# A change to a kernel

A Trainium2 kernel in raw Bass. Each change is traced through the code before it is run; then its result is given, and at the end why.

## The inputs

From the reference program:

~~~python
D_MODEL = 1024
BATCH = 1
SEQ = 256
DEPTH = 2
N_A_LAYERS = max(1, DEPTH // 2)
N_B_LAYERS = DEPTH - N_A_LAYERS
DIFF_HEADS = 8
DIFF_QK_DIM = 64
DIFF_V_DIM = 2 * DIFF_QK_DIM
T5_BUCKETS = 32
T5_MAX_DISTANCE = 128
MLA_HEADS = 16
MLA_QK_NOPE = 128
MLA_QK_ROPE = 64
MLA_V_DIM = 128
MLA_Q_LORA = 512
MLA_KV_LORA = 256
ROPE_BASE = 10000.0
D_FF = 2816
CONV_WIDTH = 3
PLE_DIM = 256
Q_BLOCK = 128
RMS_EPS = 1e-6
NEG_INF = -1e30
POS_OFFSET_MAX = 1024
GRID_W = 64
CTX_LEN = 256
N_MIXERS = 2
HEAD_DIM = 64
NORM_EPS = 1e-6
ATTN_SCALE = HEAD_DIM ** -0.5
A_HEADS = 16
A_KV_HEADS = 4
A_GROUP = A_HEADS // A_KV_HEADS
A_WIDTH = A_HEADS * HEAD_DIM
A_KV_WIDTH = A_KV_HEADS * HEAD_DIM
A_IN = 2 * A_WIDTH + 2 * A_KV_WIDTH
ROPE_THETA = 10000.0
ROPE_AXIS_DIM = HEAD_DIM // 2
ROPE_HALF = ROPE_AXIS_DIM // 2
B_HEADS = 16
B_WIDTH = B_HEADS * HEAD_DIM
B_IN = 4 * B_WIDTH
WIN_R = 8
WIN_C = 16
N_A_LAYERS_2 = (DEPTH + N_MIXERS - 1) // N_MIXERS
N_B_LAYERS_2 = DEPTH // N_MIXERS
def setup_inputs(seed=0):
    out = dict(first_inputs(seed))
    for name, value in second_inputs(seed + 1).items():
        if name != "x":
            out[name + "_2"] = value
    return out
def setup_inputs(seed=0):
    import zlib
    import numpy as np
    out = dict(_drawn_inputs(seed))
    spreads = {}
    factors = {'a_lam_k1': 8.0,
     'a_lam_q2': 8.0,
     'kv_norm': 4.726,
     'ckv_norm': 4.801,
     'k_nope_norm': 8.0,
     'k_pe_norm': 8.0,
     'b_cq_norm': 8.0,
     'b_q_nope_norm': 8.0,
     'b_q_pe_norm': 8.0,
     'ffn_conv_b': 3.682,
     'ple_norm': 6.194,
     'ctx_2': 4.431,
     'norm_g_2': 8.0,
     'b_mod_2': 8.0,
     'a_q_norm_g_2': 8.0,
     'a_k_norm_g_2': 8.0,
     'b_rpb_2': 64.0,
     'final_norm_g_2': 7.911}
    for name, (base, spread) in spreads.items():
        noise = np.random.default_rng([zlib.crc32(name.encode()), seed]).standard_normal(out[name].shape)
        drawn = base * np.exp(spread * noise) if base else spread * noise
        out[name] = __import__('jax').numpy.asarray(drawn.astype(out[name].dtype))
    for name, factor in factors.items():
        out[name] = (out[name] * factor).astype(out[name].dtype)
    return out
~~~

## The kernel

This version passes the check below. Parts that the changes do not touch are left out, as marked.

~~~python
import math
from contextlib import ExitStack
import numpy as np
import concourse.bass as bass
from concourse import mybir
F32 = mybir.dt.float32
F32R = mybir.dt.float32r
BF16 = mybir.dt.bfloat16
I32 = mybir.dt.int32
ACT = mybir.ActivationFunctionType
ALU = mybir.AluOpType
AX = mybir.AxisListType.X
P = 128
T = 256
D = 1024
KD = D // P
FF = 2816
FT = FF // P
PT = 8
# ... lines 20 to 66 left out
CC = {}
_n = 0
for _name, _m in CCOLS:
    CC[_name] = _n
    _n += _m
# ... lines 72 to 78 stand in the diff
    _p += _m
    TEND.append(_p)
    TBLK.append(_b)
    TVAL.append(_v)
    if _name == "ukv":
# ... lines 84 to 86 left out
TBLOCKS, TVALS = _b, _v
WIDE = [("q", 0, START["a_q"] + 4), ("q", 1, START["a_q"] + 8), ("kv", 0, START["a_kv"] + 4)]
TDIM = {"dq": 512, "uqp": 64, "uqn": 128, "ukn": 128}
AT_UNITS = {"l0": 16, "l1": 16, "a": 32, "b": 16}
AT_JOBS = {"l0": 8, "l1": 8, "a": 16, "b": 8}
# ... lines 92 to 110 left out
def program(nc, x_tok, wst, wmod, vec, cst, x_t, ctx_t, p_t, pos, pos4, tab, rpb, lam4, grow, y_t):
    with ExitStack() as ctx:
        def sb(name, shape, dt=F32):
            return ctx.enter_context(nc.sbuf_tensor(name, shape, dt))
        def sem(name):
            return ctx.enter_context(nc.semaphore(name))
# ... lines 117 to 123 left out
        B = sb("B", [P, 8192])
        V = sb("V", [P, NV])
        C = sb("C", [P, NC])
# ... lines 127 to 141 left out
        QT = mv[:, 0:4096].rearrange("p (n t) -> p n t", t=T)
        QP = mv[:, 4096:6144].rearrange("p (n t) -> p n t", t=T)
        KN = mv[:, 6144:10240].rearrange("p (n t) -> p n t", t=T)
        VA = mv[:, 10240:14336].rearrange("p (n c) -> p n c", n=2)
        KP = B[:, 7936:8192]
# ... lines 147 to 152 left out
        POSI, POSF, ANG, TURN, RED = (mv[:, 10240 + T * i:10240 + T * (i + 1)] for i in range(5))
        KEYI, KEYF, TKEY = (mv[:, 12160 + 64 * i:12224 + 64 * i] for i in range(3))
        TAB = mv[:, 12352:12352 + 21]
# ... lines 156 to 159 left out
        LAMV, LAMP = mv[:, 11776:12032], mv[:, 12032:12160]
# ... lines 161 to 194 left out
        CAUSAL = C[:, CC["causal"]:CC["causal"] + P]
# ... lines 196 to 229 left out
        def bc(ap, n):
            return ap.unsqueeze(1).broadcast_to([P, n, ap.shape[1]])
        G = [ctx.enter_context(nc.psum_tensor(f"G{i}", [P, 512], F32)) for i in range(2)]
        AA = ctx.enter_context(nc.psum_tensor("A", [P, 2048], F32))
        RO = ctx.enter_context(nc.psum_tensor("R", [P, 1024], F32))
        A = [AA[:, 512 * i:512 * i + 512] for i in range(4)]
        R, O = RO[:, 0:512], RO[:, 512:1024]
        ST = [R, O]
# ... lines 238 to 240 left out
        in_vec, in_cst, in_x, in_cx, in_tab, in_p, in_nb, in_lam = (
            sem("in_vec"), sem("in_cst"), sem("in_x"), sem("in_cx"), sem("in_tab"), sem("in_p"), sem("in_nb"),
            sem("in_lam"))
        x_hi, x_lo, x_full = sem("x_hi"), sem("x_lo"), sem("x_full")
        h_upd = sem("h_upd")
        tm_mm, tm_sq, tm_ss, tm_rt, tm_rc, tm_ap, tm_tr, tm_ev, tm_xl, tm_v, in_row = (
            sem("tm_mm"), sem("tm_sq"), sem("tm_ss"), sem("tm_rt"), sem("tm_rc"), sem("tm_ap"), sem("tm_tr"),
            sem("tm_ev"), sem("tm_xl"), sem("tm_v"), sem("in_row"))
# ... lines 249 to 252 left out
        rp_mm, rp_a, rp_b, rp_ok = sem("rp_mm"), sem("rp_a"), sem("rp_b"), sem("rp_ok")
        at_s, at_b, at_mx, at_ex, at_rc, at_lm, at_pa, at_p, at_t, at_tc, at_pv, at_g, at_oh, at_o = (
# ... lines 255 to 279 left out
        RSW = {}
# ... lines 281 to 291 left out
        RP = {"l1_kpe": 0, "l1_uqp": 1, "a_q": 9, "a_k": 17}
# ... lines 293 to 297 left out
        def _(sp):
# ... lines 299 to 324 left out
        def _(pe):
            mm = nc.tensor.matmul
# ... lines 327 to 363 left out
            def row_stats(name, out=R, part=None, halves=False):
                n0, m, _ = RSW[name]
# ... lines 366 to 380 left out
            def col_stats(name, out, squares):
                n0, m, _ = RSW[name]
                for i in range(m):
                    pe.wait_ge(row_sq, n0 + i + 1)
                    for j in range(2):
                        for tt in range(2):
                            k = mm(out[:, 2 * tt:2 * tt + 2], squares[i][:, j * T + tt * P:j * T + tt * P + P],
                                   ONES[:, 0:2], start=(i == 0 and j == 0 and tt == 0), stop=(i == m - 1 and j == 1),
                                   skip_group_check=True)
# ... lines 390 to 396 stand in the diff
                    pe.wait_ge(tm_ap, TBLK[u - 2] + 2)
                for k in range(kt):
                    p = TEND[u] - panels + k // per
# ... lines 400 to 403 left out
                    for tt in range(2):
                        m = mm3(outs[tt][:, 0:width], XH[:, x + k, tt * P:(tt + 1) * P], XL[:, x + k, tt * P:(tt + 1) * P],
# ... lines 406 to 412 left out
            def token_turn(u):
                for tt in range(2):
                    b = TBLK[u] + tt
                    pe.wait_ge(tm_ap, b + 1)
                    if u:
                        pe.wait_ge(tm_ev, b - 1)
# ... lines 419 to 444 left out
            def head_stat(c, ones):
# ... lines 446 to 448 left out
                mm(A[c % 2][:, :], ones, HSQ[:, c % 2, :], start=True, stop=True,
                   skip_group_check=True).then_inc(hn_mm, 1)
# ... lines 451 to 454 left out
            def head_unit(tag, order, width, ready):
                kt = max(k for _, k in order) + 1
                done = 0
                for n, (c, k) in enumerate(order):
                    i = c * kt + k
                    pe.wait_ge(w_hi, START[tag] + i // PT + 1)
                    pe.wait_ge(w_lo, START[tag] + i // PT + 1)
                    ready(k)
                    wh, wl = wtile((START[tag] + i // PT) % SPL, i % PT)
                    dst = A[c][:, 0:width]
                    if width == 2 * T:
                        dst = dst.rearrange("p (a t) -> p a t", a=2)
                        xk, xr = X2H[:, k, :, :], X2L[:, k, :, :]
                    else:
                        xk, xr = XH[:, k, :], XL[:, k, :]
                    m = mm3(dst, wh, wl, xk, xr, k == 0, k == kt - 1)
                    left = [c2 * kt + k2 for c2, k2 in order[n + 1:]] + [len(order)]
                    now = min(left) // PT
                    if now > done:
                        m.then_inc(w_used, now - done)
                        done = now
                    yield
# ... lines 477 to 479 left out
            def attention(s, scores, value, filler=0, behind=None, meanwhile=(0, 0), first=0, last=None, ready=()):
                units = attn_units(s)
                width = 1 if s == "l0" else 2
                for n in range(first, len(units) + 3 if last is None else last):
                    if behind is not None and n > len(units):
                        advance(behind, meanwhile[n - len(units) - 1])
                    if n < len(units):
                        a = AU0[s] + n
                        if a >= 2:
                            pe.wait_ge(at_ex, 2 * (a - 1))
                        scores(A[2 * (a % 2):2 * (a % 2) + 2], units[n]).then_inc(at_s, 1)
                    if n < len(units) + 2:
                        fill(filler)
                    def turn():
                        if 2 <= n <= len(units) + 1:
                            nk = units[n - 2][2]
                            a = AU0[s] + n - 2
                            for u, copied in ready:
                                if n - 2 == u:
                                    pe.wait_ge(tm_v, copied)
                            pe.wait_ge(at_p, a + 1)
                            if a >= 1:
                                pe.wait_ge(at_tc, a)
                            for c in range(width):
                                for k in range(nk):
                                    m = nc.tensor.transpose(ST[c][:, k * P:(k + 1) * P],
                                                            PRB[a % 3][:, c, k * P:(k + 1) * P], IDT)
                            m.then_inc(at_t, 1)
                    def values():
                        if n >= 3 and units[n - 3][4]:
                            p, qt, nk, job, last = units[n - 3]
                            pe.wait_ge(at_tc, AU0[s] + n - 2)
                            j = AJ0[s] + job
                            if j >= 2:
                                pe.wait_ge(at_g, j - 1)
                            value(G[j % 2], att(s, j), units[n - 3]).then_inc(at_pv, 1)
                    if s == "a":
                        turn()
                        values()
                    else:
                        values()
                        turn()
            def distances(c):
# ... lines 523 to 532 left out
                for j in range(16):
                    for i in range(3):
                        mm(near[:, 16 * j:16 * j + 16], STEP[c][:, j * T:j * T + P],
                           TABB[:, i, 0:2, :].rearrange("p g h -> p (g h)"), start=(i == 0), stop=(i == 2),
                           skip_group_check=True)
                    for i in range(3):
                        m = mm(far[:, 32 * j:32 * j + 32], STEP[c][:, j * T + P:(j + 1) * T],
                               TABB[:, i, :, :].rearrange("p g h -> p (g h)"), start=(i == 0), stop=(i == 2),
                               skip_group_check=True)
                m.then_inc(t_mm, 1)
            def first_unit(u, at4):
                name, g, end = FIRST[u]
                outs = G if u % 2 == 0 else ST
# ... lines 546 to 562 left out
            def first_turn(u):
                outs = G if u % 2 == 0 else ST
# ... lines 565 to 603 left out
            def ffn(layer):
# ... lines 605 to 620 left out
                def down(par, pslot, ready, p, first, last):
                    take(p)
                    pe.wait_ge(f_h, ready)
# ... lines 624 to 658 left out
                        row_stats(b)
            ffn(0)
            ple(0)
# ... lines 662 to 668 stand in the diff
                elif name == "ckv":
                    token_unit(u, 8, 320, 3, XS["l1"], lambda: token_turn(0))
                elif name in ("uqp", "uqn"):
# ... lines 672 to 676 left out
                if u >= 2 and TOKEN[u - 1][0] != "ukv":
# ... lines 678 to 680 left out
                elif u == 4:
                    pe.wait_ge(m_ok, 2)
                if 4 <= u <= 8:
# ... lines 684 to 712 stand in the diff
                gemm_unit(U0["l1_o"] + u, START["l1_o"] + 4 * u, 0, 16, 0, 2)
                if u == 2:
                    row_stats("ac", R[:, T:2 * T])
            ffn(1)
            ple(1)
            def gemm_wide(tag, n, fresh=None, u0=0):
                for u in range(u0, n):
                    gemm_unit(U0[tag] + u, START[tag] + u, 0, KD, 0, 1, 512, X2H, X2L, fresh if u == 0 else None)
                    yield u
            sets = [A, [G[0][:, :], G[1][:, :], R, O], A]
# ... lines 723 to 756 left out
            def wide_turn(u):
                n = 2 if WIDE[u][0] == "kv" else 4
                for tt in range(4):
                    pe.wait_ge(tm_ap, TBLOCKS + 4 * u + tt + 1)
                    if n == 2:
                        pe.wait_ge(tm_v, TVALS + tt + 1)
                    for i in range(n):
                        m = nc.tensor.transpose(sets[u][tt][:, i * P:(i + 1) * P], TOKA[:, tt, i * P:(i + 1) * P], IDT)
                    m.then_inc(tm_tr, 1)
            def wide_rotate(u, banks):
                pe.wait_ge(tm_ev, TBLOCKS + 4 * u + 4)
                for i, bank_of in enumerate(banks):
                    src = Q2[:, 4 * u + i, 0:T] if u < 2 else K2[:, i, 0:T]
                    mm(bank_of[:, 0:T], ROT2, src, start=True, stop=True, skip_group_check=True).then_inc(rp_mm, 1)
# ... lines 771 to 774 left out
            wide_unit(1, None, lambda: wide_turn(0), lambda: wide_rotate(0, sets[0]))
            pe.wait_ge(tm_ev, TBLOCKS + 4)
            pe.wait_ge(rp_a, RP["a_q"] + 4)
# ... lines 778 to 788 stand in the diff
                for c in range(2):
                    m = mm(out[c][:, 0:nk * P], Q2[64 * c:64 * c + 64, t, qt * P:(qt + 1) * P],
                           K2[64 * c:64 * c + 64, t // 4, k0:512], start=True, stop=True, skip_group_check=True)
                return m
            def value_a(out, pt, unit):
                t, qt, nk, *_ = unit
                for k in range(nk):
                    for c in range(2):
                        kv = 2 * (t // 4) + c
# ... lines 798 to 809 stand in the diff
            row_stats("b")
            fill(MODS * KD - fills[0])
            for u in range(4):
                gemm_unit(U0["b_q"] + u, START["b_q"] + 2 * u, 0, KD, 0, 2, fresh=XS["b"] if u == 0 else None)
                if u == 0:
                    row_stats("bc", O)
                elif u == 1:
                    pe.wait_ge(m_y, 4)
                    for q in range(4):
                        m = nc.tensor.transpose(A[1][:, 32 * q:32 * q + 32], YG[:, q * P:(q + 1) * P], IDT[0:32, 0:32])
# ... lines 820 to 845 left out
            def value_b(out, pt, unit):
                t = unit[0]
                for k in range(4):
                    for c in range(2):
                        hd = 2 * t + c
# ... lines 851 to 853 left out
            def first_scores():
                pe.wait_ge(tm_v, TVALS + 8)
# ... lines 856 to 860 left out
            first_o = head_unit("b_o", [(c, k) for c in range(2) for k in range(7)] + [(0, 7), (1, 7)], T, lambda k: pe.wait_ge(at_o, AT_JOBS["a"] + k + 1))
# ... lines 862 to 877 left out
        def _(dv):
# ... lines 879 to 889 left out
            def ahead(p):
                while nxt[0] < min(p + SPL, NPAN):
                    split_lo(nxt[0], nxt[0] % SPL, nxt[0] % RAWS)
                    nxt[0] += 1
# ... lines 894 to 920 left out
            def rope(r, sin, src):
                dv.wait_ge(rp_mm, r + 1)
                if r >= 2:
                    dv.wait_ge(rp_ok, r - 1)
                v.tensor_tensor(ATP[:, r % 2, 0:T], src[:, 0:T], sin, ALU.mult).then_inc(rp_a, 1)
            biased = [0]
            def scaled(s, n):
                units = attn_units(s)
                nk = units[n - 1][2]
                a = AU0[s] + n - 1
                sm, rc = small(92, a, 2), small(98, a, 2)
                dv.wait_ge(at_ex, 2 * (a + 1))
                v.reciprocal(rc, sm).then_inc(at_rc, 1)
                dv.wait_ge(at_rc, a + 1)
                if s == "l0":
                    p0, p1 = PRB[a % 3][:, 0, 0:nk * P], PRB[a % 3][:, 1, 0:nk * P]
                    v.tensor_scalar(p1, p1, rc[:, 1:2], LAM, ALU.mult, ALU.mult).then_inc(at_lm, 1)
                    dv.wait_ge(at_lm, a + 1)
                    v.scalar_tensor_tensor(p0, p0, rc[:, 0:1], p1, ALU.mult, ALU.add).then_inc(at_p, 1)
                else:
                    for c in range(2):
                        pr = PRB[a % 3][:, c, 0:nk * P]
                        i = v.tensor_scalar(pr, pr, rc[:, c:c + 1], None, ALU.mult)
                        i.then_inc(at_p if c else at_pa, 1)
            def attention(s, bias, take_out=None, first=0, last=None, done=0):
                units = attn_units(s)
                for n in range(first, len(units) + 4 if last is None else last):
                    if n < len(units):
                        a = AU0[s] + n
                        sc = lanes(a, units[n][2])
                        dv.wait_ge(at_s, a + 1)
                        b = bias(sc, units[n])
                        if b is not None:
                            biased[0] += 1
                            b.then_inc(at_b, 1)
                            dv.wait_ge(at_b, biased[0])
                        v.tensor_reduce(small(80, a, 2), sc, AX, ALU.max, negate=True).then_inc(at_mx, 1)
                    if max(1, done + 1) <= n <= len(units):
                        scaled(s, n)
                    if take_out is not None and n >= 4 and units[n - 4][4]:
                        un = units[n - 4]
                        j = AJ0[s] + un[3]
                        dv.wait_ge(at_pv, j + 1)
                        take_out(un, G[j % 2], j)
            def no_bias(sc, un):
                return None
            v.memset(SC[:, :, :], 0.0).then_inc(m_zero, 1)
            v.memset(EPSC, EPS).then_inc(small_ok, 1)
            split_lo(0, 0, 0)
# ... lines 970 to 975 stand in the diff
            link(v.tensor_scalar(TKEY, KEYF, THR, None, ALU.add))
            link(v.tensor_tensor(TD, TAB3, PREV3, ALU.subtract))
            for i in range(3):
                link(v.tensor_copy(THI, TD))
                link(v.tensor_tensor(TABB[:, i, :, :], THI.unsqueeze(1).broadcast_to([P, 4, 8]),
                                     OWN.unsqueeze(2).broadcast_to([P, 4, 8]), ALU.mult))
                if i < 2:
# ... lines 983 to 989 stand in the diff
                    j = made[0]
                    st = v.tensor_scalar(STEP[0][:, j * T:(j + 1) * T], POSF, TKEY[:, j:j + 1], None, ALU.is_ge)
# ... lines 992 to 1012 left out
            def products_of_lambda():
                dv.wait_ge(in_lam, 16)
                link(v.tensor_tensor(LAMP, LAMV[:, 0:128], LAMV[:, 128:256], ALU.mult))
                v.tensor_reduce(SM[:, 4:6], LAMP.rearrange("p (a c) -> p a c", a=2), AX, ALU.add).then_inc(l_dve, 1)
            dv.wait_ge(q_gain, 4)
            def masked_biases(c):
# ... lines 1019 to 1021 left out
                v.tensor_tensor(TBQ[:, 0, :, :, at], near[:, 0:T].rearrange("p (k g h) -> p h g k", g=2, h=8),
                                CAUSAL4[:, 2:4, at].unsqueeze(1).broadcast_to([P, 8, 2, 16]), ALU.add).then_inc(t_near, 1)
                v.tensor_tensor(TBF[:, :, :, at], far[:, :].rearrange("p (k g h) -> p h g k", g=4, h=8),
                                CAUSAL4[:, :, at].unsqueeze(1).broadcast_to([P, 8, 4, 16]), ALU.add).then_inc(t_far, 1)
            for u, (name, g, end) in enumerate(FIRST):
                outs = G if u % 2 == 0 else ST
# ... lines 1028 to 1048 left out
                if name != "v":
# ... lines 1050 to 1054 left out
                    for tt in range(2):
                        b = 2 * u + tt
                        sc = token_scale(b, 8)
# ... lines 1058 to 1131 left out
            def ffn(layer):
# ... lines 1133 to 1169 left out
                for b in range(4):
                    used(p0 + 66)
                    v.tensor_tensor(H[:, 2 * b:2 * b + 2, :], H[:, 2 * b:2 * b + 2, :],
                                    A[b][:, :].rearrange("p (a t) -> p a t", a=2), ALU.add).then_inc(h_upd, 1)
                ahead(p0 + 66)
            def ple(layer):
# ... lines 1176 to 1181 left out
                for u in range(5):
# ... lines 1183 to 1190 left out
                    if u:
                        dv.wait_ge(p_m, 4 * layer + u)
                        v.tensor_tensor(flat2(H, u - 1), flat2(H, u - 1), PG[:, (u - 1) % 2, :],
                                        ALU.add).then_inc(h_upd, 1)
# ... lines 1195 to 1202 left out
            def modulated(layer, r, src, ks):
# ... lines 1204 to 1206 left out
                for k in ks:
                    xn[0] += 1
                    dv.wait_ge(x_hi, xn[0])
                    v.scalar_tensor_tensor(XL[:, 8 * r + k, :], XT[r][:, k, :], MD[:, layer, r, k:k + 1],
                                           XH[:, 8 * r + k, :].bitcast(F32), ALU.add, ALU.subtract).then_inc(x_lo, 1)
# ... lines 1212 to 1215 left out
            def token_rest(u):
                at, n = (0, 4) if u == 0 else (4, 2)
                for tt in range(2):
                    b = TBLK[u] + tt
                    dv.wait_ge(tm_ev, b + 1)
# ... lines 1221 to 1226 stand in the diff
                    ahead(START["l1_dq"] + 1)
                    dv.wait_ge(row_rt, RSW["l1"][2] + 1)
                    v.reciprocal(RCOL[:, :], RCOL[:, :]).then_inc(row_ok, 1)
                    dv.wait_ge(row_ok, RSW["l1"][2] + 1)
                    dv.wait_ge(in_row, 16)
                elif u == 1:
# ... lines 1233 to 1238 stand in the diff
                heads = {"dq": 1, "ckv": 2, "uqp": 8}.get(name, 4)
                if u >= 2:
                    for tt in range(2):
                        b = TBLK[u] + tt
                        dv.wait_ge(tm_sq, b + 1)
                        v.tensor_reduce(token_sum(b, heads), SQB[:, tt, :].rearrange("p (h d) -> p h d", h=heads), AX,
                                        ALU.add).then_inc(tm_ss, 1)
                if u == 2:
                    token_rest(1)
                elif u == 3:
                    modulators(1, O, [(0, 0, 2), (1, 2, 4)])
                for tt in range(2):
                    b = TBLK[u] + tt
                    sc = token_scale(b, heads)
                    dv.wait_ge(tm_rt, b + 1)
                    v.reciprocal(sc, sc).then_inc(tm_rc, 1)
# ... lines 1255 to 1262 left out
                    elif name == "ckv":
                        link(v.scalar_tensor_tensor(TOK[:, tt, 0:256], outs[tt][:, 0:256], sc[:, 0:1], GROW[:, 512:768],
                                                    ALU.mult, ALU.mult))
                        v.tensor_scalar(TOK[:, tt, 256:384].rearrange("p (a c) -> p a c", a=2), bc(outs[tt][:, 256:320], 2),
                                        sc[:, 1:2], None, ALU.mult).then_inc(tm_ap, 1)
                    else:
                        v.tensor_tensor(TOK[:, tt, :].rearrange("p (h d) -> p h d", h=heads),
                                        outs[tt].rearrange("p (h d) -> p h d", h=heads),
                                        sc.unsqueeze(2).broadcast_to([P, heads, 512 // heads]), ALU.mult).then_inc(tm_ap, 1)
                if 4 <= u <= 8:
                    if u == 4:
                        dv.wait_ge(r_sin, 2)
# ... lines 1275 to 1287 stand in the diff
            row_factor("a", 0)
            modulated(0, 0, H, range(KD))
            modulators(2, O, [(1, 0, 3)])
            sets = [A, [G[0][:, :], G[1][:, :], R, O], A]
            def wide_rope(u):
                banks = ST if u == 2 else sets[u]
                for i in range(len(banks)):
                    rope(RP["a_q"] + 4 * u + i, SIN2, banks[i])
            for u, (name, g, end) in enumerate(WIDE):
# ... lines 1297 to 1300 left out
                def summed(tt):
                    b = 4 * u + tt
                    dv.wait_ge(tm_sq, TBLOCKS + b + 1)
                    v.tensor_reduce(token_sum(b, heads), SQA[:, b % 2, 0:width].rearrange("p (h d) -> p h d", h=heads), AX,
                                    ALU.add).then_inc(tm_ss, 1)
                def applied(tt):
                    b = 4 * u + tt
                    sc = token_scale(b, heads)
                    dv.wait_ge(tm_rt, TBLOCKS + b + 1)
                    v.reciprocal(sc, sc).then_inc(tm_rc, 1)
                    dv.wait_ge(tm_rc, TBLOCKS + b + 1)
                    if u:
                        dv.wait_ge(tm_tr, TBLOCKS + b - 3)
                    if name == "kv":
                        dv.wait_ge(tm_v, TVALS + tt + 1)
                    v.tensor_tensor(TOKA[:, tt, 0:width].rearrange("p (h d) -> p h d", h=heads),
                                    sets[u][tt][:, 0:width].rearrange("p (h d) -> p h d", h=heads),
                                    sc.unsqueeze(2).broadcast_to([P, heads, 64]), ALU.mult).then_inc(tm_ap, 1)
# ... lines 1319 to 1324 left out
                applied(2)
                applied(3)
                ahead(end)
# ... lines 1328 to 1335 stand in the diff
            def gated(o, z, j):
                n = j - AJ0["a"]
# ... lines 1338 to 1344 stand in the diff
                used(e)
                g = G[(U0["a_o"] + u) % 2] if u else A[0]
                v.scalar_tensor_tensor(H[:, u, :], g[:, 0:T], MD[:, 0, 0, 16 + u:17 + u], H[:, u, :], ALU.mult,
                                       ALU.add).then_inc(h_upd, 1)
                v.scalar_tensor_tensor(CX[:, u, :], g[:, T:512], MD[:, 0, 1, 16 + u:17 + u], CX[:, u, :], ALU.mult,
                                       ALU.add).then_inc(bank_free[(U0["a_o"] + u) % 2], 1)
# ... lines 1351 to 1384 left out
            for u in range(4):
# ... lines 1386 to 1390 left out
                for c in range(2):
# ... lines 1392 to 1395 left out
                    v.scalar_tensor_tensor(H[:, t, :], out, MD[:, 1, 0, 16 + t:17 + t], H[:, t, :],
                                           ALU.mult, ALU.add).then_inc(h_upd if c == 0 else bank_free[(U0["b_o"] + u) % 2], 1)
# ... lines 1398 to 1402 left out
        def _(ac):
# ... lines 1404 to 1410 left out
            def ahead(p):
                while nxt[0] < min(p + SPL, NPAN):
                    n = nxt[0]
                    split_hi(n, n % SPL, n % RAWS, 16 * (n // RAWS + 1))
                    nxt[0] += 1
# ... lines 1416 to 1428 left out
            def head_root(c, dim, w=512):
# ... lines 1430 to 1432 left out
                act(HRS[:, c % 2, 0:w], A[c % 2][:, 0:w], ACT.Sqrt, bias=EPSC, scale=1.0 / dim).then_inc(hn_rt, 1)
# ... lines 1434 to 1437 left out
            def attention(s, out=None, first=0, last=None):
                units = attn_units(s)
                width = 1 if s == "l0" else 2
                for n in range(first, len(units) + 4 if last is None else last):
                    if 2 <= n <= len(units) + 1:
                        p, qt, nk, job, last = units[n - 2]
                        a = AU0[s] + n - 2
                        j = AJ0[s] + job
                        ac.wait_ge(at_t, a + 1)
                        if j >= 2:
                            ac.wait_ge(at_pv, j - 1)
                        q = qt % 2
                        act(att(s, j)[:, 0:width, 0:nk, q * P:(q + 1) * P],
                            RO[:, :].rearrange("p (l k q) -> p l k q", l=2, k=4)[:, 0:width, 0:nk, :],
                            ACT.Copy).then_inc(at_tc, 1)
                    if n < len(units):
                        nk = units[n][2]
                        a = AU0[s] + n
                        sc = lanes(a, nk)
                        ac.wait_ge(at_mx, a + 1)
                        if a >= 3:
                            ac.wait_ge(at_t, a - 2)
                        for c in range(2):
                            act(PRB[a % 3][:, c, 0:nk * P], sc[:, c, :], ACT.Exp, bias=small(80 + c, a, 1),
                                accum_out=small(92 + c, a, 1)).then_inc(at_ex, 1)
                    if n == len(units):
                        load_table(ACT.Sqrt)
                    if out is not None and n >= 4 and units[n - 4][4]:
                        j = AJ0[s] + units[n - 4][3]
                        ac.wait_ge(at_pv, j + 1)
                        out(units[n - 4], G[j % 2])
            def always(k):
                pass
            def after(tag):
                def ready(k):
                    evacuated(ac, U0[tag] + k // 2)
                return ready
            def updated(base, per=2):
# ... lines 1476 to 1491 stand in the diff
            def first_use():
                for j in range(2):
# ... lines 1494 to 1499 left out
            def first_out(u):
                name, g, end = FIRST[u]
                outs = G if u % 2 == 0 else ST
                for tt in range(2):
                    ac.wait_ge(tm_tr, 2 * u + tt + 1)
                    dst = QT if name == "q" else KT0
                    act(dst[:, 4 * g:4 * g + 4, tt * P:(tt + 1) * P], outs[tt][:, :].rearrange("p (k t) -> p k t", k=4),
                        ACT.Copy, scale=QG["l0"] if name == "q" else col("ak")).then_inc(tm_ev, 1)
            for u, (name, g, end) in enumerate(FIRST):
                outs = G if u % 2 == 0 else ST
# ... lines 1510 to 1521 left out
                for tt in range(2):
# ... lines 1523 to 1527 left out
                    if name == "v":
                        act(V0[:, tt, g * 512:(g + 1) * 512], outs[tt][:, :], ACT.Copy,
                            scale=RCOL[:, tt:tt + 1]).then_inc(tm_v, 1)
# ... lines 1531 to 1533 left out
                    act(HSQ[:, tt, :], outs[tt][:, :], ACT.Square, scale=RCOL[:, tt:tt + 1]).then_inc(tm_sq, 1)
# ... lines 1535 to 1645 left out
            def token_out(u):
                name, g, kt, panels = TOKEN[u]
                for tt in range(2):
# ... lines 1649 to 1662 left out
                    i.then_inc(tm_ev, 1)
            def token_root(u, tt, heads):
# ... lines 1665 to 1669 left out
                if TOKEN[u][0] == "ckv":
                    act(token_scale(b, 2)[:, 0:1], token_sum(b, 2)[:, 0:1], ACT.Sqrt, bias=EPSC, scale=1.0 / 256)
                    act(token_scale(b, 2)[:, 1:2], token_sum(b, 2)[:, 1:2], ACT.Sqrt, bias=EPSC,
                        scale=1.0 / 64).then_inc(tm_rt, 1)
                else:
# ... lines 1675 to 1681 stand in the diff
                    act(RCOL[:, :], R[:, 0:4:2], ACT.Sqrt, bias=EPSC, scale=1.0 / D).then_inc(row_rt, 1)
                elif u == 1:
                    ahead(TEND[0] + 1)
# ... lines 1685 to 1690 stand in the diff
                for tt in range(2):
                    if tt == 0:
                        ac.wait_ge(tm_mm, len(FIRST) + u + 1)
                    else:
                        ac.wait_ge(w_used, TEND[u])
                    if name == "ukv":
                        act(VA[:, tt, g * 512:(g + 1) * 512], outs[tt], ACT.Copy).then_inc(tm_v, 1)
# ... lines 1698 to 1701 left out
                    if name == "dq":
                        act(SQB[:, tt, :], outs[tt], ACT.Square, scale=RCOL[:, tt:tt + 1],
                            accum_out=token_sum(b, 1)).then_inc(tm_sq, 1)
                    elif name == "ckv":
                        act(SQB[:, tt, 0:256], outs[tt][:, 0:256], ACT.Square, scale=RCOL[:, tt:tt + 1],
                            accum_out=token_sum(b, 2)[:, 0:1])
                        act(SQB[:, tt, 256:320], outs[tt][:, 256:320], ACT.Square, scale=RCOL[:, tt:tt + 1],
                            accum_out=token_sum(b, 2)[:, 1:2]).then_inc(tm_sq, 1)
                    else:
                        act(SQB[:, tt, :], outs[tt], ACT.Square).then_inc(tm_sq, 1)
                if name != "ukv":
                    for tt in range(2):
# ... lines 1714 to 1725 stand in the diff
            root("a", 0, D)
            modulated(0, 0, 8, range(KD))
            rows_out(2)
            sets = [A, [G[0][:, :], G[1][:, :], R, O], A]
            def wide_out(u):
                for tt in range(4):
                    ac.wait_ge(tm_tr, TBLOCKS + 4 * u + tt + 1)
# ... lines 1733 to 1739 left out
                    i.then_inc(tm_ev, 1)
            for u, (name, g, end) in enumerate(WIDE):
# ... lines 1742 to 1746 left out
                def squared(tt):
                    b = 4 * u + tt
                    if tt < 3:
                        ac.wait_ge(tm_mm, len(FIRST) + len(TOKEN) + 3 * u + tt + 1)
                    else:
                        ac.wait_ge(w_used, end)
                    if b >= 2:
                        ac.wait_ge(tm_ss, TBLOCKS - 4 + b - 1)
                    act(SQA[:, b % 2, 0:width], sets[u][tt][:, 0:width], ACT.Square).then_inc(tm_sq, 1)
                    if name == "kv":
                        act(V2[:, tt, 0:T], sets[u][tt][:, 256:512], ACT.Copy).then_inc(tm_v, 1)
                def rooted(tt):
                    b = 4 * u + tt
                    ac.wait_ge(tm_ss, TBLOCKS - 4 + b + 1)
# ... lines 1761 to 1766 left out
                squared(3)
                rooted(2)
                rooted(3)
# ... lines 1770 to 1776 stand in the diff
                    wide_out(2)
            attention("a")
            for u in range(8):
                ahead(START["a_o"] + u + 1)
# ... lines 1781 to 1783 left out
            act(YG, A[0][0:32, :], ACT.Copy).then_inc(m_y, 1)
# ... lines 1785 to 1790 left out
            ac.wait_ge(x_lo, XS["bc"])
            for u in range(4):
# ... lines 1793 to 1795 left out
                act(flat2(ZB, u), G[(U0["b_z"] + u) % 2][:, :], ACT.Silu).then_inc(bank_free[(U0["b_z"] + u) % 2], 1)
            for u in range(8):
                ahead(START["b_k"] + u + 1)
            for g in range(2):
# ... lines 1800 to 1803 left out
                for tt in (2, 3, 0, 1) if g else range(4):
                    if tt < 3:
                        ac.wait_ge(tm_mm, len(FIRST) + len(TOKEN) + 9 + 3 * g + tt + 1)
                    else:
                        ac.wait_ge(w_used, e)
                    act(V2[:, tt, g * 512:(g + 1) * 512], sets[g][tt], ACT.Copy).then_inc(tm_v, 1)
# ... lines 1810 to 1830 left out
        def _(gp):
            g = nc.gpsimd
            def squares(name, src, ready, count=4):
                n0, m, _ = RSW[name]
# ... lines 1835 to 1857 left out
            def after(tag):
                def ready(i):
                    evacuated(gp, U0[tag] + i)
                return ready
            def updated(base, per=1):
                def ready(i):
# ... lines 1864 to 1963 left out
def _value_tiles(w, per):
    k, c = w.shape
    return w.reshape(k // P, P, c // P // per, per, P).transpose(2, 0, 3, 1, 4).reshape(-1, P, P)
# ... lines 1967 to 2023 left out
def kernel(**inputs):
# ... lines 2025 to 2029 left out
    ukv = a["w_ukv"].reshape(256, 16, 256)
# ... lines 2031 to 2033 left out
    perm = np.concatenate([np.arange(64 * h, 64 * h + 64) for h in order])
    w_b = a["b_w_in_2"][0]
    qkv = a["a_w_qkv"][0]
    parts = {
        "l0_q": _value_tiles(qkv[:, :1024], 4), "l0_k": _value_tiles(qkv[:, 1024:2048], 4),
        "l0_v": _value_tiles(qkv[:, 2048:], 4),
        "l0_o": _tiles(a["a_w_o"][0]),
# ... lines 2041 to 2048 stand in the diff
        "b_q": _tiles(w_b[:, :1024]), "b_k": _tiles(w_b[:, 1024:2048]), "b_v": _value_tiles(w_b[:, 2048:3072], 4),
        "b_z": _tiles(w_b[:, 3072:]), "b_o": _tiles(a["b_w_out_2"][0]),
# ... lines 2051 to 2055 left out
    for name, m in STREAM:
        assert len(parts[name]) == m * PT, name
    wst = np.concatenate([parts[name] for name, _ in STREAM]).reshape(NPAN, PT, P, P).transpose(0, 2, 1, 3)
# ... lines 2059 to 2081 left out
    tab = np.concatenate([np.tile(np.concatenate([table, prev, _thresholds()[:, None]], 1), (4, 1)), own], 1)
    pos = a["positions"].astype(np.int32)
# ... lines 2084 to 2103 left out
~~~

## The check

Each version is built for the chip and then run in the instruction-level simulator with its race detector on. The run must end, and the outputs must be finite and agree with the reference within bounds. A version can fail by a data race, a semaphore race, a deadlock, NaN or inf, wrong values, a read of memory that it has not written, or a refusal by the build. The simulator fills memory that was never written with NaN and refuses most reads of bytes that still belong to an earlier tile.

## Change 1, to the kernel above

~~~diff
--- before.py
+++ after.py
@@ -72,7 +72,7 @@
 NC = _n
 FIRST = [(name, g, START[f"l0_{name}"] + 4 * g + 4) for name in ("q", "k", "v") for g in range(2)]
 TOKEN = ([("dq", 0, 8, 4), ("ckv", 0, 8, 3)] + [("uqp", g, 4, 2) for g in range(2)] + [("uqn", g, 4, 2) for g in range(4)]
-         + [(name, g, 2, 1) for g in range(4) for name in ("ukn", "ukv")])
+         + [(name, g, 2, 1) for name in ("ukn", "ukv") for g in range(4)])
 TEND, TBLK, TVAL = [], [], []
 _p, _b, _v = START["l1_dq"], 8, 4
 for _name, _g, _k, _m in TOKEN:
@@ -390,7 +390,9 @@
                     k.then_inc(row_mm, 1)
             def token_unit(u, x, width, per, fresh=None, midway=None):
                 name, g, kt, panels = TOKEN[u]
-                outs = [G[0][:, :], G[1][:, :]] if u % 2 == 0 else A[0:2]
+                outs = [G[0][:, :], G[1][:, :]] if u % 2 == 0 else ST if name == "ukv" else A[0:2]
+                if name == "ukv" and u % 2 and TOKEN[u - 2][0] != "ukv":
+                    pe.wait_ge(rp_a, RP["a_q"])
                 if u >= 2 and TOKEN[u - 2][0] == "ukv":
                     pe.wait_ge(tm_v, TVAL[u - 2] + 2)
                 elif u >= 2:
@@ -662,7 +664,28 @@
             fill(FILLED * KD - fills[0])
             evacuated(pe, U0["pg0"] + 2)
             evacuated(pe, U0["pg0"] + 3)
+            def scores_l1(out, unit):
+                p, qt, nk, *_ = unit
+                for c in range(2):
+                    mm(out[c][:, 0:nk * P], QT[:, 2 * p + c, qt * P:(qt + 1) * P], KN[:, 2 * p + c, 0:nk * P],
+                       start=True, stop=False, skip_group_check=True)
+                for c in range(2):
+                    m = mm(out[c][:, 0:nk * P], QP[64 * c:64 * c + 64, p, qt * P:(qt + 1) * P],
+                           KP[64 * c:64 * c + 64, 0:nk * P], start=False, stop=True, skip_group_check=True)
+                return m
+            def value_l1(out, pt, unit):
+                p = unit[0]
+                for c in range(2):
+                    for k in range(2):
+                        hd = 2 * p + c
+                        m = mm(out[:, c * T + k * P:(c + 1) * T], VA[:, k, hd * P:(hd + 1) * P], pt[:, c, k, k * P:T],
+                               start=(c == 0 and k == 0), stop=(k == 1), skip_group_check=True)
+                return m
             for u, (name, g, kt, panels) in enumerate(TOKEN):
+                if u == len(TOKEN) - 1:
+                    pe.wait_ge(tm_ev, TBLOCKS)
+                    pe.wait_ge(rp_ok, RP["a_q"])
+                    attention("l1", scores_l1, value_l1, last=2)
                 if name == "dq":
                     token_unit(u, 0, 512, 2, XS["l1"] - KD)
                     col_stats("l1", R, [RSQ[:, i % 2, :] for i in range(4)])
@@ -684,29 +707,9 @@
                     for r in range(2 * u - 8, min(2 * u - 6, 9)):
                         pe.wait_ge(tm_ev, TBLK[1] + 2 if r == 0 else TBLK[2 + (r - 1) // 4] + 2)
                         rotate(r, ROT, KP if r == 0 else QP[:, r - 1, :], ST)
-            def scores_l1(out, unit):
-                p, qt, nk, *_ = unit
-                for c in range(2):
-                    mm(out[c][:, 0:nk * P], QT[:, 2 * p + c, qt * P:(qt + 1) * P], KN[:, 2 * p + c, 0:nk * P],
-                       start=True, stop=False, skip_group_check=True)
-                for c in range(2):
-                    m = mm(out[c][:, 0:nk * P], QP[64 * c:64 * c + 64, p, qt * P:(qt + 1) * P],
-                           KP[64 * c:64 * c + 64, 0:nk * P], start=False, stop=True, skip_group_check=True)
-                return m
-            def value_l1(out, pt, unit):
-                p = unit[0]
-                for c in range(2):
-                    for k in range(2):
-                        hd = 2 * p + c
-                        m = mm(out[:, c * T + k * P:(c + 1) * T], VA[:, k, hd * P:(hd + 1) * P], pt[:, c, k, k * P:T],
-                               start=(c == 0 and k == 0), stop=(k == 1), skip_group_check=True)
-                return m
-            pe.wait_ge(tm_ev, TBLOCKS)
-            pe.wait_ge(tm_v, TVALS)
-            pe.wait_ge(rp_ok, RP["a_q"])
             first_o = head_unit("l1_o", [(0, k) for k in range(14)] + [(1, k) for k in range(8)] + [(0, 14), (0, 15)]
                                 + [(1, k) for k in range(8, 16)], T, lambda k: pe.wait_ge(at_g, AJ0["l1"] + k // 2 + 1))
-            attention("l1", scores_l1, value_l1, 0, first_o, (4, 3))
+            attention("l1", scores_l1, value_l1, 0, first_o, (4, 3), first=2, ready=((1, TVALS),))
             advance(first_o, 32)
             pe.wait_ge(at_g, AJ0["a"])
             for u in range(1, 4):
@@ -778,11 +781,6 @@
             wide_unit(2, None, lambda: wide_turn(1), lambda: wide_rotate(1, sets[1]))
             pe.wait_ge(tm_ev, TBLOCKS + 8)
             pe.wait_ge(rp_a, RP["a_q"] + 8)
-            for u in gemm_wide("a_z", 8):
-                if u == 1:
-                    wide_turn(2)
-                elif u == 3:
-                    wide_rotate(2, ST)
             def scores_a(out, unit):
                 t, qt, nk, *_ = unit
                 k0 = 0 if nk == 4 else T
@@ -798,12 +796,20 @@
                         m = mm(out[64 * c:64 * c + 64, 0:T], V2[:, k + (0 if nk == 4 else 2), kv * 64:(kv + 1) * 64],
                                pt[:, c, k, :], start=(k == 0), stop=(k == nk - 1), skip_group_check=True)
                 return m
-            pe.wait_ge(tm_ev, TBLOCKS + 12)
-            pe.wait_ge(rp_ok, RP["a_k"] + 2)
+            for u in gemm_wide("a_z", 8):
+                if u == 1:
+                    wide_turn(2)
+                elif u == 3:
+                    wide_rotate(2, ST)
+                elif u == 6:
+                    pe.wait_ge(tm_ev, TBLOCKS + 12)
+                    pe.wait_ge(rp_ok, RP["a_k"] + 2)
+                    attention("a", scores_a, value_a, last=2)
+            first_o = head_unit("a_o", [(0, k) for k in range(KD)], 2 * T, lambda k: pe.wait_ge(at_o, 2 * k + 2))
+            attention("a", scores_a, value_a, first=2, last=4)
             evacuated(pe, U0["a_z"] + 6)
             evacuated(pe, U0["a_z"] + 7)
-            first_o = head_unit("a_o", [(0, k) for k in range(KD)], 2 * T, lambda k: pe.wait_ge(at_o, 2 * k + 2))
-            attention("a", scores_a, value_a, 0, first_o, (2, 2))
+            attention("a", scores_a, value_a, 0, first_o, (2, 2), first=4)
             advance(first_o, KD)
             for u in gemm_wide("a_o", 8, None, 1):
                 pass
@@ -970,6 +976,7 @@
             nxt[0] = 1
             dv.wait_ge(in_vec, 16)
             x_rest(H, "attn0", 0, KD)
+            ahead(0)
             dv.wait_ge(in_tab, 48)
             link(v.tensor_copy(POSF, POSI.bitcast(I32)))
             link(v.tensor_copy(KEYF, KEYI.bitcast(I32)))
@@ -983,7 +990,6 @@
                     link(v.tensor_tensor(TREST, TD, THI, ALU.subtract))
                     link(v.tensor_copy(TD, TREST))
             v.memset(SM[:, 32:33], 0.0).then_inc(t_tab, 1)
-            ahead(0)
             made = [0]
             def steps_of_first(n):
                 for _ in range(n):
@@ -1221,6 +1227,9 @@
                     v.tensor_tensor(XL[:, at:at + n, tt * P:(tt + 1) * P],
                                     A[2 + tt][:, 0:n * P].rearrange("p (k t) -> p k t", k=n),
                                     XH[:, at:at + n, tt * P:(tt + 1) * P].bitcast(F32), ALU.subtract).then_inc(tm_xl, 1)
+            def bias_l1(sc, un):
+                d = sc[:, :, un[1] * P:(un[1] + 1) * P]
+                return v.tensor_tensor(d, d, bc(CAUSAL, 2), ALU.add)
             for u, (name, g, kt, panels) in enumerate(TOKEN):
                 outs = [G[0][:, :], G[1][:, :]] if u % 2 == 0 else A[0:2]
                 if u == 0:
@@ -1233,6 +1242,9 @@
                     ahead(TEND[0] + 1)
                     token_rest(0)
                 ahead(TEND[u] - 1)
+                if u == len(TOKEN) - 1:
+                    attention("l1", bias_l1, None, 0, 2)
+                    scaled("l1", 2)
                 if name == "ukv":
                     ahead(TEND[u])
                     continue
@@ -1275,13 +1287,10 @@
                     for r in range(2 * u - 8, min(2 * u - 6, 9)):
                         rope(r, CS[:, 1, :], ST[r % 2])
                 ahead(TEND[u])
-            def bias_l1(sc, un):
-                d = sc[:, :, un[1] * P:(un[1] + 1) * P]
-                return v.tensor_tensor(d, d, bc(CAUSAL, 2), ALU.add)
             def out_l1(un, o, j):
                 dv.wait_ge(at_oh, un[0] + 1)
                 v.tensor_tensor(flat2(XL, un[0]), o[:, :], flat2(XH, un[0]).bitcast(F32), ALU.subtract).then_inc(at_g, 1)
-            attention("l1", bias_l1, out_l1)
+            attention("l1", bias_l1, out_l1, 2, None, 2)
             add_out("l1_o", 4, "ffn1", True)
             ffn(1)
             ple(1)
@@ -1328,8 +1337,10 @@
             for u in range(4):
                 ahead(START["a_z"] + u + 1)
             wide_rope(2)
-            for u in range(8):
+            for u in range(7):
                 ahead(START["a_z"] + u + 1)
+            attention("a", no_bias, None, 0, 2)
+            scaled("a", 2)
             def out_a(un, o, j):
                 t, r = un[0], un[1] // 2
                 gated(o, Z2[:, t, r * T:(r + 1) * T], j)
@@ -1338,7 +1349,7 @@
                 if n >= 2:
                     dv.wait_ge(at_o, n - 1)
                 v.tensor_tensor(TMP[n % 2], o[:, 0:T], z, ALU.mult).then_inc(at_g, 1)
-            attention("a", no_bias, out_a)
+            attention("a", no_bias, out_a, 2, None, 2)
             for u in range(8):
                 e = START["a_o"] + u + 1
                 ahead(e)
@@ -1476,16 +1487,16 @@
                 def ready(k):
                     ac.wait_ge(h_upd, base + k // per + 1)
                 return ready
-            ac.dma_start(POSI.bitcast(I32), pos.broadcast_to([P, T])).then_inc(in_tab, 16)
-            ac.dma_start(KEYI.bitcast(I32), pos4).then_inc(in_tab, 16)
-            ac.dma_start(TAB, tab).then_inc(in_tab, 16)
-            ac.dma_start(LAMV, lam4.broadcast_to([P, T])).then_inc(in_lam, 16)
             def arrived(k):
                 ac.wait_ge(in_x if k < 4 else in_x2, 16)
             ac.wait_ge(small_ok, 1)
             load_table(ACT.Sqrt)
             split_hi(0, 0, 0, 16)
             nxt[0] = 1
+            ac.dma_start(POSI.bitcast(I32), pos.broadcast_to([P, T])).then_inc(in_tab, 16)
+            ac.dma_start(KEYI.bitcast(I32), pos4).then_inc(in_tab, 16)
+            ac.dma_start(TAB, tab).then_inc(in_tab, 16)
+            ac.dma_start(LAMV, lam4.broadcast_to([P, T])).then_inc(in_lam, 16)
             ac.wait_ge(in_vec, 16)
             x_high(H, "attn0", 0, KD, arrived)
             ahead(0)
@@ -1675,7 +1686,7 @@
                     act(token_scale(b, heads), token_sum(b, heads), ACT.Sqrt, bias=EPSC,
                         scale=1.0 / TDIM[TOKEN[u][0]]).then_inc(tm_rt, 1)
             for u, (name, g, kt, panels) in enumerate(TOKEN):
-                outs = [G[0][:, :], G[1][:, :]] if u % 2 == 0 else A[0:2]
+                outs = [G[0][:, :], G[1][:, :]] if u % 2 == 0 else ST if name == "ukv" else A[0:2]
                 if u == 0:
                     ahead(START["l1_dq"] + 1)
                     ac.wait_ge(row_mm, RSW["l1"][0] + RSW["l1"][1])
@@ -1685,6 +1696,8 @@
                     token_out(0)
                     rows_out(1)
                 ahead(TEND[u] - 1)
+                if u == len(TOKEN) - 1:
+                    attention("l1", None, 0, 2)
                 if u == 0:
                     ac.wait_ge(row_ok, RSW["l1"][2] + 1)
                 heads = {"dq": 1, "ckv": 2, "uqp": 8}.get(name, 4)
@@ -1714,12 +1727,12 @@
                         token_root(u, tt, heads)
                 if u >= 2 and TOKEN[u - 1][0] != "ukv":
                     token_out(u - 1)
-                if u == len(TOKEN) - 1:
+                if u == len(TOKEN) - 2:
                     load_table(ACT.Exp)
                 ahead(TEND[u])
             def out_l1(un, o):
                 act(flat2(XH, un[0]), o[:, :], ACT.Copy).then_inc(at_oh, 1)
-            attention("l1", out_l1)
+            attention("l1", out_l1, 2)
             splits("l1_o", 4, "ffn1", True)
             ffn(1)
             ple(1)
@@ -1770,7 +1783,8 @@
                 ahead(end)
             for u in range(8):
                 e = START["a_z"] + u + 1
-                ahead(e)
+                if u < 7:
+                    ahead(e)
                 ac.wait_ge(w_used, e)
                 act(Z2[:, u, :], G[(U0["a_z"] + u) % 2][:, :], ACT.Silu).then_inc(bank_free[(U0["a_z"] + u) % 2], 1)
                 if u == 1:
@@ -2041,8 +2055,7 @@
         "l1_dq": _value_tiles(a["b_w_dq"][0], 4), "l1_ckv": _wide_tiles(dkv, 3),
         "l1_uqp": _value_tiles(uq[:, :, 128:].reshape(512, 1024), 4),
         "l1_uqn": _value_tiles(uq[:, :, :128].reshape(512, 2048), 4),
-        "l1_kv": np.stack([_value_tiles(ukv[:, :, 128 * i:128 * i + 128].reshape(256, 2048), 4).reshape(4, PT, P, P)
-                           for i in range(2)], 1).reshape(-1, P, P),
+        "l1_kv": np.concatenate([_value_tiles(ukv[:, :, 128 * i:128 * i + 128].reshape(256, 2048), 4) for i in range(2)]),
         "l1_o": _tiles(a["b_w_o"][0]),
         "a_q": _value_tiles(w_a[:, :1024][:, perm], 4), "a_kv": _value_tiles(w_a[:, 1024:1536], 4),
         "a_z": _tiles(w_a[:, 1536:][:, perm]), "a_o": _tiles(a["a_w_out_2"][0][perm]),
~~~

### Trace

1. The hunks, in order.
 - TOKEN: the last eight entries become ukn 0-3 (u = 8..11), then ukv 0-3 (u = 12..15).
 - PE `token_unit`: odd ukv units write `ST` = R, O in place of A[0:2], with a wait on `rp_a`.
 - PE token loop: l1 scores and values are defined earlier. At u = 15, `attention("l1", ..., last=2)` runs first.
 - PE after the loop: the waits on `tm_ev`, `tm_v` and `rp_ok` go. They split up: `tm_ev` and `rp_ok` move to u = 15, and `tm_v` becomes `ready=((1, TVALS),)`. The resumed call has `first=2`.
 - PE "a": the first two score units run inside `a_z` at u = 6, trips 2-3 come before the evacuation waits, the rest after.
 - DVE: `ahead(0)` earlier; l1 and a attention split at 2 with an extra `scaled(..., 2)`; one `ahead` fewer in a_z.
 - ACT: four input DMAs issued later; `outs` as on PE; attention at u = 15; Exp table loaded at u = 14; one `ahead` skipped.
 - Host: the kv panels are concatenated, all K then all V.

2. Weight order. TOKEN now consumes four ukn panels, then four ukv panels, one each. `np.concatenate` of i = 0 and i = 1 gives that order: 32 tiles each, 8 per panel. The sizes and order agree.

3. Do ukn units still use one set of banks on all engines? u = 8, 10 use G and u = 9, 11 use A[0:2] on PE, ACT and DVE. DVE keeps the old `outs` formula, but executes `continue` for ukv, so it never reads the ukv `outs`. The printed wait before reuse is `tm_ap` at TBLK[u-2]+2, and it holds for consecutive ukn as it did for consecutive uqn.

4. u = 13 writes R and O first. Earlier tenants are the l1 rotations r = 0..8, made at u = 4..8. The reader is `rope`, whose DVE multiply increments `rp_a`. `pe.wait_ge(rp_a, RP["a_q"])` is 9, which covers all nine. u = 15 waits for `tm_v` at TVAL[13]+2, so the copies of unit 13 out of R and O are over.

5. Early l1 scores at u = 15. AU0 of l1 is 16, so units 0 and 1 use A[0:2] and A[2:4]. The last token data in A comes from u = 11 and the token turns. `pe.wait_ge(tm_ev, TBLOCKS)` covers the evacuated turns and thereby QT, QP and KN. `rp_ok` at 9 covers the rotated QP and KP. With n = 0 and 1 no transpose and no value runs. This part is ordered.

6. What happens to at_p? DVE at u = 15 runs attention for n = 0, 1. At n = 1, `scaled("l1", 1)` handles a = 16; then `scaled("l1", 2)` handles a = 17. So `at_p` reaches 18 from scores and exponentials alone. The resumed call has done = 2, so scaling restarts at n = 3 with a = 18; no unit is scaled twice or missed.

7. ACT at u = 15 runs `attention("l1", None, 0, 2)` first: Exp for a = 16 and 17, `at_ex` to 36. The Exp table was loaded at u = 14, and only Copy follows in the token loop. Only after that does it wait for `tm_mm` and for `w_used` at TEND[15], then copy `outs[tt]`, now R and O, into VA and increment `tm_v`.

8. PE after unit 15's matmuls calls attention with first=2. Trip n = 2:
 - scores of a = 18 wait for `at_ex` >= 34. ACT gave that before its unit 15 copies.
 - `fill(0)`: filler is 0.
 - `values()` needs n >= 3; skipped.
 - `turn()`: n-2 = 0. `ready` holds only (1, TVALS), so `if n - 2 == u` is false and no `tm_v` wait is made. `pe.wait_ge(at_p, 17)` is met by step 6. `at_tc` >= 16 was met by l0.
 - The transposes then write `ST[c][:, k*P:(k+1)*P]`, which is R and O from column 0.

9. Does anything order these writes after ACT's reads of R and O? Candidates: `at_ex` 34 precedes the copies in ACT's queue; `at_p` 17 depends on `at_ex` of a = 16; `at_tc` 16 is l0's; `w_used` is raised by PE itself. The wait on `tm_v` at TVALS comes only at n = 3, in time for VA's use by the first value but one trip after R and O are overwritten. The removed `pe.wait_ge(tm_v, TVALS)` used to stand ahead of all this, and the odd units then lay in A[0:2]. ACT's copy of O can start only once the last matmul of unit 15 is done, while PE needs only the a = 18 scores in between. So PE writes R and O while ACT reads or has yet to read the ukv values. The Trainium skill's page on PSUM makes a TensorE write and a ScalarE access of one bank and quadrant at once a collision. Columns 0 to 127 or more are also the very bytes to be copied.

10. Could an omitted line close it? The printed frame around `token_unit` and the whole of `attention` are visible; lines 672-676 and 678-680 sit in the loop, with u = 15's branch among them. The added `ready` argument with TVALS would be pointless were such a wait already made there. The forecast rests on the printed lines.

11. The a part. AU0 is 32: scores at u = 6 use A, after `tm_ev` and `rp_ok` waits that cover wide turn and rotation. n = 2, 3 write ST, last read by the rope, which `rp_ok` covers. The first value with a last flag is at n = 5 for these two-unit jobs, after both evacuations of G. ACT runs its Silu copies of units 6 and 7 before attention; PE has issued both, so its wait on `at_ex` 66 does not form a cycle. `ahead` for a_z unit 7 is skipped on DVE and ACT, but `ahead(p)` works up to p + SPL, and PE's own need is for a panel already inside that reach.

12. Start-up. The later DMAs precede ACT's wait for `in_vec` and are still covered by `in_tab` 48 and `in_lam` 16. DVE's `ahead(0)` follows `x_rest`, matching ACT's `x_high` then `ahead(0)`; no cycle shows.

13. Weighing: the a and start-up parts hold. The unguarded transpose of l1 unit 0 into R and O against ACT's copy of the last ukv unit is present on every schedule. Wrong V values for the last heads would follow, but the detector should meet the race first.

Verdict before the run: it fails with a data race (chance of passing: 7 in 100).

### Result

The version failed with a data race.

~~~text
PsumBankConflict: PSUM bank conflict (core 0): PE WRITE(R) and the earlier Activation READ(R) both use PSUM bank 6, partitions 0-31, and nothing orders them: the earlier instruction is Activation instruction #461 and engine PE is only synchronized with Activation instructions through #458.
Prior Instruction I-10862 : ACT Activation wait:S[tm_mm]>=22 out=[dt.float32@M_set+11776:[[14336, 128], [1, 512]]] in=[dt.float32@R_set:[[1024, 128], [1, 512]], 0, 1, 0] func=ActivationFunctionType.Copy  update:S[tm_v]++1
Current Instruction I-3095 :  PE Matmult wait:S[at_tc]>=16 out=[dt.float32@R_set:[[1024, 128], [1, 128]]] in=[dt.float32@C_set:[[1474, 128], [1, 128]], dt.float32@RSQ_set:[[1024, 128], [1, 128]]] start_tensor_calc=True stop_tensor_calc=True is_transpose=True tile_size=(128, 128) tile_position=(0, 0) 
~~~

## Trying a fix

Step 9 found it: Activation's READ(R) waiting on `tm_mm` 22 (6+15+1) is unit 15's ukv copy; PE's transposing WRITE(R) waiting on `at_tc` 16 is l1 unit 0's. `ready=((1, TVALS),)` set it off; trip 2 must wait for TVALS, covering R and O.

~~~diff
--- before.py
+++ after.py
@@ -710,5 +710,5 @@
             first_o = head_unit("l1_o", [(0, k) for k in range(14)] + [(1, k) for k in range(8)] + [(0, 14), (0, 15)]
                                 + [(1, k) for k in range(8, 16)], T, lambda k: pe.wait_ge(at_g, AJ0["l1"] + k // 2 + 1))
-            attention("l1", scores_l1, value_l1, 0, first_o, (4, 3), first=2, ready=((1, TVALS),))
+            attention("l1", scores_l1, value_l1, 0, first_o, (4, 3), first=2, ready=((0, TVALS),))
             advance(first_o, 32)
             pe.wait_ge(at_g, AJ0["a"])
~~~

With 0, `turn` at n = 2 waits for `tm_v` at TVALS before its first transpose, so all ukv copies are over; the later values inherit the wait. ACT's copies need only `tm_mm` and `w_used` from matmuls already issued, and its early `attention` waits on scores already made, so no cycle arises. The remaining risk is a second fault that this race hid, likely in the a part or in left-out buffer aliases; it seems small. Chance of passing: 90 in 100.

The patched version passed the check.

The run confirms that waiting for TVALS at trip 2 removes the reported conflict and that no further fault stops the check; the patched version was not run on a chip. The patch cures the fault: the transposes now follow the copies out of R and O. It gives up the overlap of those transposes with the copies, while the early scores stay. A `tm_v` wait just before the resumed call would also do.

## Why change 1 failed

The next write by another engine to a bank and quadrant must be ordered after the last copy out of it; a wait that stands only before the first use of what was copied may come too late. Before the change, odd `ukv` units used `A[0:2]`, and a `tm_v` wait for all copies preceded the whole of l1's attention. The Trainium skill's PSUM page makes the same overlap a hardware collision with wrong reads, so a chip can meet the fault too: wrong reads where the accesses coincide, and overwritten values where a transpose lands before the copy has read them.

The trace in hindsight. Step 9, prepared by steps 7 and 8, decided it.

Step 10 rested on left-out lines of the loop; the message settles that nothing there orders PE behind the copy. The start `AU0` of 16 in step 5 agrees with the printed unit counts and with the wait in the message. Step 11's two-unit jobs are inferred from 32 units and 16 jobs. The patched version keeps the moved a part and start-up code and passes, which settles those doubts for the check. The runs showed no second fault.

To carry over. When a consumer is started before the last producer unit is copied out, list each PSUM bank that its early trips write, and check that the first write to each is ordered after the last copy from that bank, since a wait placed for the copied data's consumer may come a trip too late for the bank.
